# A change to a kernel

A Trainium2 kernel in Tile. Each change is traced through the code before it is run; then its result is given, and at the end why.

## The inputs

From the reference program:

~~~python
D_MODEL = 2048
BATCH = 1
SEQ = 256
DEPTH = 1
DEC_BATCH = 8
DEC_SEQ = 1
PAST_LEN = 256
PAGE_SIZE = 128
N_HEADS = 8
HEAD_DIM = 128
KV_HEADS = 2
HPG = N_HEADS // KV_HEADS
ATTN_DIM = N_HEADS * HEAD_DIM
KV_DIM = KV_HEADS * HEAD_DIM
POOL_DIM = D_MODEL - ATTN_DIM
POOL_WINDOWS = (2, 4, 8, 16)
POOL_GROUPS = len(POOL_WINDOWS)
POOL_GW = POOL_DIM // POOL_GROUPS
POOL_BUF = max(POOL_WINDOWS) - 1
N_BRANCH = 3
PROJ_DIM = ATTN_DIM + 2 * N_BRANCH * KV_DIM + N_BRANCH * N_HEADS + POOL_DIM
ROT_DIM = HEAD_DIM // 4
ROPE_THETA = 500000.0
CMP_LEN = 32
CMP_STRIDE = 16
CMP_HID = HEAD_DIM
SEL_BLOCK = 64
SEL_TOPK = 16
WINDOW = 512
WIN_QBLK = 128
SEL_QBLK = 64
D_FF = 4 * D_MODEL
EPS = 1e-6
SCALE = HEAD_DIM ** -0.5
FORCE_SCORE = 1e4
NEG_INF = -1e30
kernel_name = 'nsa_pool_hybrid_step'
_drawn_inputs = setup_inputs
def setup_inputs(seed: int = 0) -> dict:
    key = jax.random.key(seed)
    ks = jax.random.split(key, 24)
    f32 = jnp.float32
    nrm = lambda k, shape, scale: jax.random.normal(k, shape, f32) * scale
    gain = lambda k: 1.0 + 0.05 * jax.random.normal(k, (DEPTH, D_MODEL), f32)
    n_pages = PAST_LEN // PAGE_SIZE
    n_used = DEC_BATCH * n_pages
    n_phys = n_used + max(1, n_used // 4)
    wb = min(WINDOW, PAST_LEN)
    page_table = jax.random.permutation(ks[5], n_phys)[:n_used].reshape(DEC_BATCH, n_pages).astype(jnp.int32)
    return {
        'x_prompt': nrm(ks[0], (BATCH, SEQ, D_MODEL), 1.0),
        'x_sample': nrm(ks[1], (DEC_BATCH, DEC_SEQ, D_MODEL), 1.0),
        'cache_kv': nrm(ks[2], (DEPTH, n_phys, PAGE_SIZE, 4, KV_HEADS, HEAD_DIM), 1.0),
        'state_win_kv': nrm(ks[3], (DEPTH, DEC_BATCH, wb, 2, KV_HEADS, HEAD_DIM), 1.0),
        'state_pool': nrm(ks[4], (DEPTH, DEC_BATCH, POOL_BUF, POOL_DIM), 1.0),
        'page_table': page_table,
        'norm_mix_pre': gain(ks[6]),
        'w_in': nrm(ks[7], (DEPTH, D_MODEL, PROJ_DIM), D_MODEL ** -0.5),
        'cmp_pos_k': nrm(ks[8], (DEPTH, CMP_LEN, HEAD_DIM), 0.1),
        'cmp_w1_k': nrm(ks[9], (DEPTH, CMP_LEN * HEAD_DIM, CMP_HID), (CMP_LEN * HEAD_DIM) ** -0.5),
        'cmp_w2_k': nrm(ks[10], (DEPTH, CMP_HID, HEAD_DIM), CMP_HID ** -0.5),
        'cmp_pos_v': nrm(ks[11], (DEPTH, CMP_LEN, HEAD_DIM), 0.1),
        'cmp_w1_v': nrm(ks[12], (DEPTH, CMP_LEN * HEAD_DIM, CMP_HID), (CMP_LEN * HEAD_DIM) ** -0.5),
        'cmp_w2_v': nrm(ks[13], (DEPTH, CMP_HID, HEAD_DIM), CMP_HID ** -0.5),
        'pool_w': nrm(ks[14], (DEPTH, POOL_GROUPS, POOL_GW, POOL_GW), POOL_GW ** -0.5),
        'pool_scale': 0.5 + 0.1 * jax.random.normal(ks[15], (DEPTH, POOL_DIM), f32),
        'w_o': nrm(ks[16], (DEPTH, D_MODEL, D_MODEL), D_MODEL ** -0.5),
        'norm_mix_post': gain(ks[17]),
        'norm_mlp_pre': gain(ks[18]),
        'w_up': nrm(ks[19], (DEPTH, D_MODEL, D_FF), D_MODEL ** -0.5),
        'w_down': nrm(ks[20], (DEPTH, D_FF, D_MODEL), D_FF ** -0.5),
        'norm_mlp_post': gain(ks[21]),
    }
def setup_inputs(seed=0):
    import zlib
    import numpy as np
    out = dict(_drawn_inputs(seed))
    spreads = {}
    factors = {'cmp_pos_k': 8.0}
    for name, (base, spread) in spreads.items():
        noise = np.random.default_rng([zlib.crc32(name.encode()), seed]).standard_normal(out[name].shape)
        drawn = base * np.exp(spread * noise) if base else spread * noise
        out[name] = __import__('jax').numpy.asarray(drawn.astype(out[name].dtype))
    for name, factor in factors.items():
        out[name] = (out[name] * factor).astype(out[name].dtype)
    return out
~~~

## The kernel

This version passes the check below. Parts that the changes do not touch are left out, as marked.

~~~python
from contextlib import ExitStack
import numpy as np
import concourse.bass as bass
import concourse.tile as tile
from concourse import mybir
from concourse._compat import with_exitstack
F32 = mybir.dt.float32
F32R = mybir.dt.float32r
I32 = mybir.dt.int32
AF = mybir.ActivationFunctionType
ALU = mybir.AluOpType
AX = mybir.AxisListType
D = 2048
SEQ = 256
NB = 8
T = SEQ + NB
HD = 128
NH = 8
KT = D // 128
# ... lines 20 to 38 left out
NCST = _n
def _constants():
# ... lines 41 to 56 left out
    tq = np.arange(256).reshape(2, 128)
# ... lines 58 to 91 left out
def nsa_pool_step(ctx: ExitStack, tc: tile.TileContext, ins, outs):
# ... lines 93 to 95 left out
    (y_p, y_s, kv_p, kv_s, win_p, win_s, pool_p, pool_s) = outs
    ctx.enter_context(tc.manual_schedule())
    def pool(stack, name, bufs, side="left", **kw):
# ... lines 99 to 106 left out
    def pmain():
        return ps_main.tile([128, 512], F32, name="pm", tag="pm")
    def pmisc():
        return ps_misc.tile([128, 512], F32, name="px", tag="px")
    def pacc(tag):
        return ps_acc.tile([128, 512], F32, name="pa", tag=tag)
    cs = const.tile([128, NCST], F32, name="cs")
    def C(name, rows=128):
        o, w = _OFF[name]
        return cs[:rows, o:o + w]
# ... lines 117 to 119 left out
    tp = pool(tst, "tp", 2, side="right")
# ... lines 121 to 127 left out
    more = {"from": 0, "to": 0}
    def chunk(src, a, b):
        plan.append((src, a, b))
        return len(plan) - 1
    def dma_to(n):
        while done["dma"] < min(n, len(plan)):
            i = done["dma"]
            src, a, b = plan[i]
            raw = wp.tile([128, 2048], F32, name="raw", tag="raw")
            dst = raw[:, :a * b].rearrange("p (a b) -> p a b", a=a)
            if i == 0:
                for h in range(2):
                    s_ = slice(h * (a // 2), (h + 1) * (a // 2))
                    nc.sync.dma_start(dst[:, s_], src[:, s_])
            else:
# ... lines 143 to 149 stand in the diff
            _, a, b = plan[i]
            hw = a * b // 2
            r = raws[i][:, j * hw:(j + 1) * hw]
            h_ = done["conv"]
            if more["from"] <= h_ < more["to"]:
                t_ = more["tiles"][(h_ - more["from"]) // 2]
                o = 2048 * ((h_ - more["from"]) % 2)
                wh, wl = t_[:, o:o + hw], t_[:, o + 1024:o + 1024 + hw]
            else:
# ... lines 159 to 165 stand in the diff
                dma_to(i + 4)
    def mm3(out, wh, wl, xh, xl, first, last):
        nc.tensor.matmul(out, wh, xh, start=first, stop=False)
        nc.tensor.matmul(out, wh, xl, start=False, stop=False)
        nc.tensor.matmul(out, wl, xh, start=False, stop=last)
# ... lines 171 to 177 stand in the diff
            for h in range(2):
                if before:
                    before(2 * ci + h)
                hh = 2 * c + h
                conv_to(hh + 1)
                wh, wl = halves.pop(hh)
                for m in range(4):
                    s = slice(m * 128, (m + 1) * 128)
                    for k in range(2):
# ... lines 187 to 194 stand in the diff
    clock = {"now": 0, "n": 0}
    waiting = []
    def later(d, fn):
        waiting.append((clock["now"] + d, clock["n"], fn))
        clock["n"] += 1
    def tick():
        clock["now"] += 1
        due = sorted(w for w in waiting if w[0] <= clock["now"])
        waiting[:] = [w for w in waiting if w[0] > clock["now"]]
        for _, _, fn in due:
            fn()
    def flush():
        while waiting:
            tick()
    def run(main, fill=None, ratio=1.0):
        acc_ = 0.0
        for _ in main:
            tick()
            acc_ += ratio
            while fill is not None and acc_ >= 1.0:
                acc_ -= 1.0
                if next(fill, "end") == "end":
                    fill = None
    def idle(n):
        for _ in range(n):
            yield
    def chain(*gens):
        for g_ in gens:
            yield from g_
    def drain(gen):
        for _ in gen:
            pass
    def merge(a, b, na, nb):
        ea = eb = 0.0
        live = {"a": a, "b": b}
        while live:
            k = "a" if ("b" not in live or ("a" in live and ea / na <= eb / nb)) else "b"
            if next(live[k], "end") == "end":
                del live[k]
                continue
            if k == "a":
                ea += 1
            else:
                eb += 1
            yield
# ... lines 240 to 251 left out
    o_attn = [lin_plan(w_o, 0, 512 * q, list(range(8))) for q in range(4)]
    NFC = DFF // 128 // FFC
    ups, downs = [], []
# ... lines 255 to 286 left out
    ones = const.tile([128, 128], F32, name="ones")
# ... lines 288 to 333 left out
    def rstd_of(dst, src, v):
        a, b = v
        nc.vector.tensor_scalar(a, src, 1.0 / D, EPS, op0=ALU.mult, op1=ALU.add)
        nc.scalar.activation(b, a, AF.Sqrt)
        nc.vector.reciprocal(dst, b)
        nc.vector.scalar_tensor_tensor(b, dst, -0.5, dst, op0=ALU.mult, op1=ALU.mult)
        nc.vector.tensor_tensor(b, b, a, op=ALU.mult)
        nc.vector.scalar_tensor_tensor(dst, b, 1.5, dst, op0=ALU.add, op1=ALU.mult)
    rvs = const.tile([128, 2, 10], F32, name="rvs")
    def first_norm():
        nc.scalar.activation(xs_rows, xs_rows, AF.Square, accum_out=ss[:, 8:9])
        s2 = tp.tile([128, 3], F32, name="s2t", tag="s2t", bufs=1)
        nc.vector.memset(s2[:, 2:3], 1.0)
        yield
        pr2 = pmisc()
        nc.tensor.matmul(pr2[:8, 0:1], C("tok16"), ss[:, 8:9], start=True, stop=True)
        nc.vector.tensor_reduce(s2[:, 0:2], ss[:, 0:8].rearrange("p (i c) -> p i c", i=2), axis=AX.X, op=ALU.add)
        nc.vector.tensor_copy(s2[:8, 2:3], pr2[:8, 0:1])
        rstd_of(rtok, s2, (rvs[:, 0, 0:3], rvs[:, 1, 0:3]))
        nc.vector.tensor_scalar(nrtok, rtok, -1.0, None, op0=ALU.mult)
        dg = tp.tile([128, T], F32, name="dg", tag="hx", bufs=1)
        for i in range(3):
            w = 128 if i < 2 else NB
            nc.vector.tensor_scalar(dg[:, i * 128:i * 128 + w], ident[:, :w], rtok[:, i:i + 1], None, op0=ALU.mult)
        yield from idle(3)
        pr = pmisc()
        nc.tensor.matmul(pr[:, :T], ones, dg, start=True, stop=True)
# ... lines 361 to 363 left out
        nc.gpsimd.tensor_tensor(zc[:, 0:2, :], zc[:, 0:2, :], rB[:, None, :].to_broadcast([128, 2, T]), op=ALU.mult)
        nc.gpsimd.tensor_tensor(zc[:, 2:4, :], zc[:, 2:4, :], rB[:, None, :].to_broadcast([128, 2, T]), op=ALU.mult)
        yield
    zq = [zp.tile([128, 4, T], F32, name=f"zq{i}") for i in range(2)]
    zc = zp.tile([128, 4, T], F32, name="zc")
    kx = zp.tile([128, 2, 16 + T], F32, name="kx")
    zvs = zp.tile([128, 2, T], F32, name="zvs")
    zw = zp.tile([128, 4, T], F32, name="zw")
    def z_evac(dst):
        def f(m, ps):
            nc.vector.tensor_tensor(dst(m), ps[:, :T], rB, op=ALU.mult)
# ... lines 375 to 387 stand in the diff
            pages.append(nc.sync.value_load(pt_i[0:1, j:j + 1], min_val=0, max_val=cache.shape[1] - 1))
    def page_rows(dst, b, page, slot):
        nc.sync.dma_start(dst, cache[0, bass.ds(pages[2 * b + page], 1), :, slot].rearrange("o p g d -> p (o g d)"))
    gw = tp.tile([128, KT, 32], F32, name="gw", tag="gw", bufs=1)
    G = const.tile([128, 3, 24], F32, name="G")
    def gates():
        nc.vector.tensor_tensor(gw, gw, g1[:, :, None].to_broadcast([128, KT, 32]), op=ALU.mult)
# ... lines 395 to 401 left out
        gT = tp.tile([128, T], F32, name="gT", tag="sm", bufs=2)
        nc.vector.tensor_copy(gT, pgt[:, :T])
        yield
        for i, (a, n) in enumerate(((0, 128), (128, 128), (256, 8))):
# ... lines 406 to 408 left out
            nc.vector.tensor_scalar(G[:n, i, :], G[:n, i, :], 1.0, None, op0=ALU.add)
# ... lines 410 to 412 left out
    vcR = zp.tile([128, 2, 128], F32, name="vcR")
    vcP = zp.tile([16, 2, 128], F32, name="vcP")
    def split(dst_h, dst_l, src):
        nc.scalar.activation(dst_h, src, AF.Copy)
        nc.vector.tensor_tensor(dst_l, src, dst_h.bitcast(F32), op=ALU.subtract)
    def cmp_tiles():
# ... lines 419 to 446 stand in the diff
                    o = g * 256 + page * 128
                    nc.tensor.transpose(pp[:, o:o + 128], rows[:, page, g * 128:(g + 1) * 128], ident)
            o = [r[:, :, 0:256].rearrange("p r (g x) -> p g x r", g=2)[:, :, 16 * b:16 * b + 16, :] for r in (Rh, Rl)]
            split(o[0], o[1], pp.rearrange("p (g x r) -> p g x r", g=2, r=16))
            yield
    def cmp_prompt(Rh, Rl, zt):
        for g in range(2):
            c0 = 256 + 16 * g
            o = [r[:, :, c0:c0 + 16].rearrange("p r c -> p c r") for r in (Rh, Rl)]
            split(o[0], o[1], zc[:, zt + g, 0:SEQ].rearrange("p (c r) -> p c r", r=16))
            yield
    def cmp_hidden(chunks, Rh, Rl, res):
        ph = pacc("pP")
        for c in range(2):
            for h in range(2):
                hh = 2 * chunks[c] + h
                conv_to(hh + 1)
                wh, wl = halves.pop(hh)
                s = slice(c, c + NCOL)
                for k in range(8):
                    i = 8 * h + k
                    mm3(ph[:, :NCOL], wh[:, k, :], wl[:, k, :], Rh[:, i, s], Rl[:, i, s],
                        c == 0 and i == 0, c == 1 and i == 15)
                    if k == 1:
                        conv_to(hh + 2)
                    if k % 2:
                        yield
        res.append(ph)
    def cmp_out(slot, w2s, ph):
        hx = tp.tile([128, 288], F32, name="hx", tag="hx", bufs=1)
        hu = tp.tile([128, 288], F32, name="hu", tag="hu", bufs=1)
        pb = tp.tile([128, 1], F32, name="pb", tag="pb", bufs=1)
        nc.vector.tensor_copy(pb, ph[:, 288:289])
        nc.vector.tensor_scalar(hx, ph[:, :288], pb, None, op0=ALU.add)
# ... lines 481 to 512 left out
    def v_rows():
        tiles = [zvs[:, 0, :], zvs[:, 1, :], zw[:, 2, :], zw[:, 3, :]]
        for i in range(3):
            n, s = (128, slice(i * 128, (i + 1) * 128)) if i < 2 else (8, slice(SEQ, T))
            pp = pmisc()
            for m in range(4):
                nc.tensor.transpose(pp[:n, m * 128:(m + 1) * 128], tiles[m][:, s], ident)
            dst = vrows[:, i] if i < 2 else vnew
            nc.vector.tensor_copy(dst, pp[:n].rearrange("p (a d) -> p a d", a=4))
            if i < 2:
                nc.gpsimd.dma_start(kv_p[0, 0, s, 3], dst[:, 0:2, :])
                nc.gpsimd.dma_start(win_p[0, 0, s, 1], dst[:, 2:4, :])
            else:
                nc.gpsimd.dma_start(kv_s[0, :, 0, 3], dst[:, 0:2, :])
                nc.gpsimd.dma_start(win_s[0, :, 255, 1], dst[:, 2:4, :])
            yield
    def k_rows(stage):
        for which in range(2):
            if which == 0:
                tiles = [zc[:, m, :] for m in range(4)]
            else:
                tiles = [kx[:, 0, 16:], kx[:, 1, 16:], zw[:, 0, :], zw[:, 1, :]]
            for i in range(3):
                n, s = (128, slice(i * 128, (i + 1) * 128)) if i < 2 else (8, slice(SEQ, T))
                pp = pmisc()
# ... lines 538 to 560 stand in the diff
    def pool_diff(u, q):
        for cc in range(2):
            c = 2 * q + cc
            w = POOLW[c]
            uu = u[:, 2 * cc:2 * cc + 2, :]
            cur, sh = uu, 1
            while sh < w:
                nxt = tp.tile([128, 2, 272], F32, name="nxt", tag="sm", bufs=2)
                lo = 2 * sh - 1
                nc.gpsimd.tensor_tensor(nxt[:, :, lo:272], cur[:, :, lo:272], cur[:, :, lo - sh:272 - sh], op=ALU.add)
# ... lines 571 to 577 left out
            d = tp.tile([128, 2, T], F32, name="d", tag="d", bufs=1)
            nc.vector.scalar_tensor_tensor(d[:, :, SEQ:T], uu[:, :, 272:272 + NB], 1.0 / w - 1.0,
                                           pu[:, :16].rearrange("p (k b) -> p k b", k=2), op0=ALU.mult, op1=ALU.add)
            yield
            nc.vector.scalar_tensor_tensor(d[:, :, 0:SEQ], cur[:, :, 16:272], 1.0 / w, uu[:, :, 16:272],
                                           op0=ALU.mult, op1=ALU.subtract)
            nc.vector.tensor_tensor(d[:, :, 0:16], cur[:, :, 16:32],
                                    C("inv")[:, None, 16 * c:16 * c + 16].to_broadcast([128, 2, 16]), op=ALU.mult)
            nc.vector.tensor_tensor(d[:, :, 0:16], d[:, :, 0:16], uu[:, :, 16:32], op=ALU.subtract)
            dh = tp.tile([128, 2, T], F32R, name="dh", tag="s2", bufs=5)
            dl = tp.tile([128, 2, T], F32R, name="dl", tag="s2", bufs=5)
            split(dh, dl, d)
            dpart[c] = (dh, dl)
            yield
        pp = pmisc()
        for m in range(4):
            nc.tensor.transpose(pp[:23, m * 128:(m + 1) * 128], u[:, m, 16 + 241:16 + T], ident)
        so = tp.tile([128, 512], F32, name="so", tag="d", bufs=1)[:23]
        nc.vector.tensor_copy(so, pp[:23])
        nc.gpsimd.dma_start(pool_p[0, 0, :, q * 512:(q + 1) * 512], so[0:15])
        nc.gpsimd.dma_start(pool_s[0, :, 14, q * 512:(q + 1) * 512], so[15:23])
        yield
    def pool_map(ch, q):
        for cc in range(2):
            c = 2 * q + cc
            hh = 2 * ch + cc
            conv_to(hh + 1)
            wh, wl = halves.pop(hh)
            dh, dl = dpart[c]
            for e in range(2):
                ps = pmain()
                for k in range(2):
                    s = slice(e * 128, (e + 1) * 128)
                    mm3(ps[:, :T], wh[:, k, s], wl[:, k, s], dh[:, k, :], dl[:, k, :], k == 0, k == 1)
                j = 2 * c + e
                def evac(j=j, ps=ps):
                    nc.scalar.activation(cc_hi[:, 8 + j, :], ps[:, :T], AF.Copy, scale=gsc[:, j:j + 1])
                    nc.vector.scalar_tensor_tensor(cc_lo[:, 8 + j, :], ps[:, :T], gsc[:, j:j + 1],
                                                   cc_hi[:, 8 + j, :].bitcast(F32), op0=ALU.mult, op1=ALU.subtract)
                later(1, evac)
                if e == 0:
                    conv_to(hh + 2)
                yield
    def scores(g, i, st):
        w = 128 * (i + 1)
        qs = slice(i * 128, (i + 1) * 128)
        mask = C("mk1") if i else C("mk0")
        eS = ap1.tile([128, 4, 272], F32, name="eS", tag="es", bufs=4)[:, :, :16 + w]
        den = ap1.tile([128, 12], F32, name="den", tag="den")
        nmx = ap1.tile([128, 12], F32, name="nmx", tag="nmx")
        st.update(eS=eS, den=den)
        def expo(e, j):
            s4 = slice(4 * j, 4 * j + 4)
            nc.vector.tensor_reduce(nmx[:, s4], e, axis=AX.X, op=ALU.max, negate=True)
# ... lines 632 to 646 stand in the diff
                st.update(eW=eW)
            hb = min(4, 512 // width)
            hb = 2 if hb == 3 else hb
            for h0 in range(0, 4, hb):
                pS = pmisc()
                pv = pS[:, :hb * width].rearrange("p (h k) -> p h k", h=hb)
                for h in range(hb):
                    nc.tensor.matmul(pv[:, h, :], zq[g][:, h0 + h, qs], kmat, start=True, stop=True)
                nc.vector.tensor_tensor(e[:, h0:h0 + hb, :], pv, mk[:, None, :].to_broadcast([128, hb, width]),
# ... lines 656 to 664 stand in the diff
                yield
        yield from idle(3 if i else 1)
        nc.vector.tensor_reduce(den[:, 0:4], eS[:, :, 0:16], axis=AX.X, op=ALU.add)
        nc.vector.tensor_scalar(den, den, 1e-30, None, op0=ALU.max)
        nc.vector.reciprocal(den, den)
        nc.vector.tensor_tensor(den.rearrange("p (b h) -> p b h", b=3), den.rearrange("p (b h) -> p b h", b=3),
                                G[:, i, 12 * g:12 * g + 12].rearrange("p (h b) -> p b h", b=3), op=ALU.mult)
        for j, e in enumerate((eS[:, :, 0:16], eS[:, :, 16:], eW)):
            eng = nc.gpsimd if j == 2 else nc.vector
            eng.tensor_tensor(e, e, den[:, 4 * j:4 * j + 4, None].to_broadcast([128, 4, e.shape[2]]), op=ALU.mult)
        yield from idle(2)
    def values(g, i, st):
        qs = slice(i * 128, (i + 1) * 128)
        eS, eW = st["eS"], st["eW"]
        parts = [(eS[:, :, 0:16], 16, vcP[:, g, :])]
        for k in range(i + 1):
            parts.append((eS[:, :, 16 + 128 * k:144 + 128 * k], 128, vrows[:, k, g, :]))
        for k in range(i + 1):
            parts.append((eW[:, :, 128 * k:128 * k + 128], 128, vrows[:, k, 2 + g, :]))
        po = pacc("pP")
        n = len(parts)
        pend = None
        def pv(j, pT):
            _, kw, lhsT = parts[j]
            nc.tensor.matmul(po, lhsT, pT[:kw], start=j == 0, stop=j == n - 1)
        for j, (e, kw, _) in enumerate(parts):
            pp = pmisc()
            for h in range(4):
                nc.tensor.transpose(pp[:kw, h * 128:(h + 1) * 128], e[:, h, :], ident)
            pT = ap1.tile([128, 512], F32, name="pT", tag="pT", bufs=4)
            nc.scalar.activation(pT[:kw], pp[:kw], AF.Copy)
            yield
            if pend is not None:
                pv(*pend)
                yield
# ... lines 700 to 706 stand in the diff
        for i in range(2):
            st = {}
            a = scores(g, i, st)
# ... lines 710 to 716 stand in the diff
        def load():
            n, b = divmod(len(loaded), NB)
            if n == 0:
                r = ap.tile([128, 4, 256], F32, name="rows", tag="rows", bufs=3)
                for page in range(2):
                    page_rows(r[:, page, :], b, page, 2)
                nc.sync.dma_start(r[:, 2:4, :], st_win[0, b, :, 0].rearrange("(c p) g d -> p c (g d)", p=128))
                loaded.append(r)
            elif n < 3:
                c = n - 1
                r = ap.tile([128, 4, 256], F32, name="rows", tag="rows", bufs=3)
                for k in range(2):
                    page_rows(r[:, 2 * k, :], b + k, c, 3)
                    nc.sync.dma_start(r[:, 2 * k + 1, :],
                                      st_win[0, b + k, c * 128:(c + 1) * 128, 1].rearrange("p g d -> p (g d)"))
                loaded.extend((r, r))
        for _ in range(2):
            load()
        qs = ap.tile([128, 64], F32, name="qs", tag="qs", bufs=1)
        for g in range(2):
            nc.vector.tensor_copy(qs[:, 32 * g:32 * g + 32].rearrange("p (b h) -> p b h", b=8),
                                  zq[g][:, :, SEQ:T].rearrange("p h b -> p b h"))
        nc.vector.tensor_copy(qm.rearrange("p g (b c) -> p g b c", c=36)[:, :, :, 0:4],
                              qs.rearrange("p (g b h) -> p g b h", g=2, b=8))
# ... lines 741 to 743 left out
        nc.vector.tensor_tensor(gr[:, 0, :], pw_[:, :24], C("gsel"), op=ALU.mult)
        nc.vector.tensor_tensor(gr[:, 1, :], pw_[:, :24], C("gselc"), op=ALU.mult)
        gs = ap.tile([128, 2], F32, name="gs", tag="gs", bufs=1)
        nc.vector.tensor_reduce(gs, gr, axis=AX.X, op=ALU.add)
# ... lines 748 to 758 left out
        pS = pmisc()
# ... lines 760 to 764 left out
        pS = pacc("pS")
# ... lines 766 to 771 left out
        for b in range(NB):
            load()
            r = loaded[b]
            for br in range(2):
                pp = pmisc()
# ... lines 777 to 789 left out
            if b == 1:
                pp = pmisc()
                for i in range(2):
                    nc.tensor.transpose(pp[:, i * 64:(i + 1) * 64], ec[:, i * 128:(i + 1) * 128], ident[:64, :64])
                ect = ap.tile([128, 2, 64], F32, name="ect", tag="ect", bufs=1)
                nc.vector.tensor_copy(ect, pp[:, :128].rearrange("p (a r) -> p a r", a=2))
# ... lines 796 to 805 left out
        for br in range(2):
            for g in range(2):
                p0 = 32 * (2 * br + g)
                nc.tensor.matmul(pN[p0:p0 + 32, 0:8], qs[:, 32 * g:32 * g + 32],
                                 zw[:, g, SEQ:T] if br else kx[:, g, 16 + SEQ:], start=True, stop=True)
        es = ap.tile([128, T], F32, name="es_s", tag="es_s", bufs=1)
        nc.scalar.activation(es[:, 0:256], pS[:, 0:256], AF.Copy)
        nc.vector.tensor_tensor(es[:, 256:T], pN[:, 0:8], C("smask"), op=ALU.add)
        yield
        yield from soft(es, 128, 0)
        yield from idle(2)
        pp = pmisc()
        for c in range(2):
            nc.tensor.transpose(pp[:, c * 128:(c + 1) * 128], es[:, c * 128:(c + 1) * 128], ident)
        nc.tensor.transpose(pp[:8, 256:384], es[:, 256:T], ident)
        pts = ap1.tile([128, 384], F32, name="pts", tag="pT", bufs=4)
        nc.vector.tensor_copy(pts[:, 0:256], pp[:, 0:256])
# ... lines 823 to 828 stand in the diff
            yield
            for b in range(NB):
                if b % 2 == 0:
                    load()
                r = loaded[NB * (1 + c) + b]
                for br in range(2):
# ... lines 835 to 850 left out
        split(cc_hi[:, 0:8, SEQ:T], cc_lo[:, 0:8, SEQ:T], pf[:, :64].rearrange("p (h b) -> p h b", h=8))
        yield
    u = [None, None]
    def u_tile(q):
        def f(m):
            if m == 0:
                u[q] = tp.tile([128, 4, 16 + T], F32, name="u", tag="u", bufs=1)
# ... lines 858 to 862 left out
            x_transposes(h + 2)
            x_parts(h + 2)
        if h in (2, 4, 6, 7):
            x_squares((h - 1) // 2)
    def start_loads():
        load_pages()
# ... lines 869 to 874 stand in the diff
    def rope_quantum(v):
        rope(v)
        yield
    run(linear(z_kvc, h_hi, h_lo, raw_evac, before=z_first), chain(idle(20), start_loads()), 1.0)
    R = cmp_tiles()
    fill = chain(first_norm(), rope_quantum(zc[:32, 0:2, :]), cmp_rows(0, pes[0], *R), cmp_prompt(*R, 0))
    run(linear(z_kvs, h_hi, h_lo, z_evac(lambda m: kx[:, m, 16:] if m < 2 else zvs[:, m - 2, :])), fill, 0.95)
    drain(fill)
    rope(kx[:32, :, 16:])
    res = []
    run(cmp_hidden(ck, *R, res))
    R = cmp_tiles()
    fill = chain(cmp_out(0, w2t[0], res[0]), cmp_rows(1, pes[1], *R), cmp_prompt(*R, 2), gates())
    run(linear(z_kvw, h_hi, h_lo, z_evac(lambda m: zw[:, m, :])), fill, 0.75)
    rope(zw[:32, 0:2, :])
    fill = chain(fill, v_rows())
    run(linear(z_u0, h_hi, h_lo, z_evac(u_tile(0))), fill, 0.6)
    drain(fill)
    res = []
    run(cmp_hidden(cv, *R, res))
    cc_hi = big.tile([128, KT, T], F32R, name="cc_hi", tag="C0")
    cc_lo = big.tile([128, KT, T], F32R, name="cc_lo", tag="C1")
    fill = chain(cmp_out(1, w2t[1], res[0]), pool_diff(u[0], 0))
    run(linear(z_u1, h_hi, h_lo, z_evac(u_tile(1))), fill, 0.85)
    drain(fill)
    run(pool_map(p_0, 0))
    fill = chain(idle(2), pool_diff(u[1], 1))
# ... lines 902 to 916 stand in the diff
    ap = pool(ast, "ap", 2, side="right")
    qm = ap.tile([128, 2, 288], F32, name="qm", tag="qm", bufs=1)
# ... lines 919 to 924 stand in the diff
        return f
    def last_values():
        yield from carry.pop()
    fill = merge(chain(fill, prompt_attn(1), last_values()), sample_attn(), 54, 56)
    run(chain(*[linear(o_pool[q], cc_hi, cc_lo, o_first(q)) for q in range(4)]), fill, 1.6)
    drain(fill)
    nc.scalar.activation(warm[:, 0:1], warm[:, 1:2], AF.Sqrt)
    ast.close()
    tq = pool(ctx, "tq", 3)
# ... lines 934 to 936 left out
    def new_acc(tag):
        a = tq.tile([128, T], F32, name="acc", tag=tag, bufs=1)
        nc.gpsimd.memset(a, 0.0)
        return a
    def square(src):
        sq = tq.tile([128, T], F32, name="sq", tag="sq", bufs=4)
        nc.scalar.activation(sq, src, AF.Square)
        return sq
    def accumulate(a, sq):
        nc.gpsimd.tensor_tensor(a, a, sq, op=ALU.add)
    acc0, acc1 = new_acc("acc0"), new_acc("acc1")
    last = {"sq": []}
    def o_evac(q):
        def f(m, ps):
            j = 4 * q + m
            nc.vector.tensor_tensor(mT[:, j, :], mT[:, j, :], ps[:, :T], op=ALU.add)
            def sq():
                t_ = square(mT[:, j, :])
                if j < KT - 3:
                    later(1, lambda: accumulate(acc0, t_))
                else:
# ... lines 958 to 992 stand in the diff
    rB2 = pr2[:, :T]
    steps = {}
    def h2_step(s):
        if s < KT:
            t_ = tq.tile([128, T], F32, name="t_", tag="t_")
            nc.vector.scalar_tensor_tensor(t_, mT[:, s, :], g2[:, s:s + 1], rB2, op0=ALU.mult, op1=ALU.mult)
            eng = nc.vector if s < 2 or s % 2 else nc.gpsimd
            eng.tensor_tensor(xT[:, s, :], xT[:, s, :], t_, op=ALU.add)
        k = s - 1
        if 0 <= k < KT:
            nc.scalar.activation(h2h[:, k, :], xT[:, k, :], AF.Copy, scale=g3[:, k:k + 1])
            steps[k] = square(xT[:, k, :])
        k = s - 2
        if 0 <= k < KT:
            nc.vector.scalar_tensor_tensor(h2l[:, k, :], xT[:, k, :], g3[:, k:k + 1],
                                           h2h[:, k, :].bitcast(F32), op0=ALU.mult, op1=ALU.subtract)
            accumulate(acc1, steps.pop(k))
    m2 = mp.tile([128, KT, T], F32, name="m2", tag="M")
    rB3 = const.tile([128, T], F32, name="rB3", tag="rB")
    def h2_before(j):
        if j == 0:
            for s_ in range(6):
                h2_step(s_)
        for s_ in (2 * j + 6, 2 * j + 7):
# ... lines 1017 to 1023 stand in the diff
    def y_rows():
        yp = pool(ctx, "yp", 1, side="right")
        rows["y"] = yp.tile([128, 2, D], F32, name="yrow")
        rows["o"] = yp.tile([128, 2, D], F32, name="orow")
        for kt in range(0, KT, 2):
            pp = pmisc()
            for k in range(2):
                for i in range(2):
                    nc.tensor.transpose(pp[:, i * 256 + k * 128:i * 256 + (k + 1) * 128],
                                        xT[:, kt + k, i * 128:(i + 1) * 128], ident)
            nc.vector.tensor_copy(rows["y"][:, :, kt * 128:(kt + 2) * 128], pp.rearrange("p (i c) -> p i c", i=2))
            yield
    def shift_rows():
        n = 255 * 512 // 16
        for b in range(NB):
            o = [bass.AP(tensor=t.tensor, offset=t.offset + (b * 256 + r0) * 512, ap=[[n, 16], [1, n]])
                 for t, r0 in ((win_s, 0), (st_win, 1))]
# ... lines 1041 to 1048 left out
    def out_rows():
        while True:
            if todo:
                j = todo.pop(0)
                pp = pmisc()
                for i in range(2):
                    nc.tensor.transpose(pp[:, i * 128:(i + 1) * 128], m2[:, j, i * 128:(i + 1) * 128], ident)
                nc.scalar.activation(rows["o"][:, :, j * 128:(j + 1) * 128],
                                     pp[:, :256].rearrange("p (i c) -> p i c", i=2), AF.Copy)
            yield
    for fc in range(NFC):
        ah = big.tile([128, FFC, T], F32R, name="ah", tag="C0")
        al = big.tile([128, FFC, T], F32R, name="al", tag="C1")
        def a_evac(q):
            def f(m, ps):
                j = 4 * q + m
                t_ = tq.tile([128, T], F32, name="t_", tag="t_")
                nc.vector.scalar_tensor_tensor(t_, ps[:, :T], 0.0, rB3, op0=ALU.max, op1=ALU.mult)
                def parts():
                    sq = square(t_)
                    nc.scalar.activation(ah[:, j, :], sq, AF.Copy)
                    later(1, lambda: nc.vector.tensor_tensor(al[:, j, :], sq, ah[:, j, :].bitcast(F32),
                                                             op=ALU.subtract))
                later(1, parts)
            return f
        fill = None
# ... lines 1075 to 1081 stand in the diff
                fill = shift_rows()
            run(linear(ups[fc][q], h2h, h2l, a_evac(q), before=h2_before if first else None), fill,
                1.0 if first else 0.26)
        if fc == LAST:
            acc2 = new_acc("acc0")
            last["sq"] = []
        def d_evac(q):
            def f(m, ps):
# ... lines 1090 to 1093 left out
                nc.vector.tensor_tensor(m2[:, j, :], m2[:, j, :], ps[:, :T], op=ALU.add)
                if fc == LAST:
                    def sq():
# ... lines 1097 to 1099 left out
                        else:
                            last["sq"].append(t_)
                        def gain():
                            nc.vector.tensor_scalar(m2[:, j, :], m2[:, j, :], g4[:, j:j + 1], None, op0=ALU.mult)
                            later(2, lambda: todo.append(j))
                        later(1, gain)
                    later(1, sq)
            return f
        rows_fill = out_rows()
        for q in range(4):
            run(linear(downs[fc][q], ah, al, d_evac(q)), rows_fill if fc == LAST else fill, 0.3)
            if q == 0:
                flush()
    flush()
    pr = pacc("pP")
    parts = (acc2, *last["sq"])
# ... lines 1116 to 1128 left out
    pp = pmisc()
# ... lines 1130 to 1149 left out
def kernel(**inputs):
# ... lines 1151 to 1154 left out
    for name in _INS:
        a = np.ascontiguousarray(inputs[name])
        arrays[f"in_{name}"] = a
        ins.append(nc.dram_tensor(f"in_{name}", a.shape, mybir.dt.from_np(a.dtype), kind="ExternalInput").ap())
    arrays["in_const"] = _constants()
    ins.append(nc.dram_tensor("in_const", (128, NCST), F32, kind="ExternalInput").ap())
    for i, shape in enumerate(_OUTS):
        outs.append(nc.dram_tensor(f"out_{i}", shape, F32, kind="ExternalOutput").ap())
# ... lines 1163 to 1166 left out
~~~

## The check

Each version is built for the chip and then run in the instruction-level simulator with its race detector on. The run must end, and the outputs must be finite and agree with the reference within bounds. A version can fail by a data race, a semaphore race, a deadlock, NaN or inf, wrong values, a read of memory that it has not written, or a refusal by the build. The simulator fills memory that was never written with NaN and refuses most reads of bytes that still belong to an earlier tile. Tile gives a tile its slot at its first write; tiles of one tag take their slots in the order in which the code first writes them, while other ready work may be reordered; a deadlock over slots is found when the kernel is built.

## Change 1, to the kernel above

~~~diff
--- before.py
+++ after.py
@@ -143,7 +143,7 @@
                 nc.sync.dma_start(dst, src)
             raws[i] = raw
             done["dma"] += 1
-    def conv_to(h):
+    def conv_to(h, held=None):
         while done["conv"] <= min(h, 2 * len(plan) - 1):
             i, j = divmod(done["conv"], 2)
             dma_to(i + 1)
@@ -159,7 +159,12 @@
                 wh = wp.tile([128, 1024], F32R, name="wh", tag="wh")[:, :hw]
                 wl = wp.tile([128, 1024], F32R, name="wl", tag="wl")[:, :hw]
             nc.scalar.activation(wh, r, AF.Copy)
-            nc.vector.tensor_tensor(wl, r, wh.bitcast(F32), op=ALU.subtract)
+            def low(wl=wl, r=r, wh=wh):
+                nc.vector.tensor_tensor(wl, r, wh.bitcast(F32), op=ALU.subtract)
+            if held is None:
+                low()
+            else:
+                held.append(low)
             halves[done["conv"]] = (wh.rearrange("p (a b) -> p a b", b=b), wl.rearrange("p (a b) -> p a b", b=b))
             done["conv"] += 1
             if j == 1:
@@ -171,7 +176,7 @@
     def lin_plan(w, row0, col0, order):
         return [(chunk(w[0, row0 + k * 128:row0 + k * 128 + 512, col0:col0 + 512].rearrange("(k p) f -> p k f", p=128),
                        4, 512), k) for k in order[::4]]
-    def linear(chunks, xh, xl, evac, before=None, ahead=True):
+    def linear(chunks, xh, xl, evac, before=None, held=None):
         ps = [pmain() for _ in range(4)]
         n = len(chunks)
         for ci, (c, k0) in enumerate(chunks):
@@ -187,8 +192,8 @@
                         kk = k0 + 2 * h + k
                         mm3(ps[m][:, :T], wh[:, k, s], wl[:, k, s], xh[:, kk, :], xl[:, kk, :],
                             ci == 0 and h == 0 and k == 0, ci == n - 1 and h == 1 and k == 1)
-                    if m == 0 and (ahead or ci < n - 1 or h == 0):
-                        conv_to(hh + 2)
+                    if m == 0:
+                        conv_to(hh + 2, held if ci == n - 1 and h == 1 else None)
                     if ci == n - 1 and h == 1:
                         evac(m, ps[m])
                     yield
@@ -375,13 +380,13 @@
         return f
     half_swap = list(range(16, 32)) + list(range(16))
     cosb, sinb = C("cos", 32), C("sin", 32)
-    def rope(v, sw=None):
+    def rope(v, sw=None, eng=nc.gpsimd):
         if sw is None:
             sw = tp.tile([128, 2, T], F32, name="sw", tag="sm", bufs=2)[:32]
         nc.vector.stream_shuffle(sw, v, half_swap)
-        nc.gpsimd.tensor_tensor(sw, sw, sinb[:, None, :].to_broadcast([32, 2, T]), op=ALU.mult)
+        eng.tensor_tensor(sw, sw, sinb[:, None, :].to_broadcast([32, 2, T]), op=ALU.mult)
         nc.vector.tensor_tensor(v, v, cosb[:, None, :].to_broadcast([32, 2, T]), op=ALU.mult)
-        nc.gpsimd.tensor_tensor(v, v, sw, op=ALU.add)
+        eng.tensor_tensor(v, v, sw, op=ALU.add)
     pages = []
     def load_pages():
         for j in range(16):
@@ -419,28 +424,28 @@
         Rh = big.tile([128, 16, RC], F32R, name="Rh", tag="C0")
         Rl = big.tile([128, 16, RC], F32R, name="Rl", tag="C1")
         return Rh, Rl
+    cmp_loaded = ([], [])
+    def cmp_load(slot):
+        b = len(cmp_loaded[slot])
+        if b < NB:
+            rows = tp.tile([128, 2, 256], F32, name="rows", tag="s2", bufs=5)
+            for page in range(2):
+                page_rows(rows[:, page, :], b, page, slot)
+            cmp_loaded[slot].append(rows)
     def cmp_rows(slot, pe, Rh, Rl):
         nc.gpsimd.memset(Rh[:, :, NCOL:RC].bitcast(F32), 0.0)
         nc.gpsimd.memset(Rl[:, :, NCOL:RC].bitcast(F32), 0.0)
-        loaded = []
-        def load():
-            b = len(loaded)
-            if b < NB:
-                rows = tp.tile([128, 2, 256], F32, name="rows", tag="s2", bufs=5)
-                for page in range(2):
-                    page_rows(rows[:, page, :], b, page, slot)
-                loaded.append(rows)
-        for _ in range(4):
-            load()
-        yield from idle(6)
+        while len(cmp_loaded[slot]) < 4:
+            cmp_load(slot)
+        yield from idle(6 if slot else 2)
         pp = pmisc()
         nc.tensor.transpose(pp[:, :32], pe, ident[:32, :32])
         o = [r[:, :, 288:290].rearrange("p r h -> p h r") for r in (Rh, Rl)]
         split(o[0], o[1], pp[:, :32].rearrange("p (h r) -> p h r", h=2))
         yield
         for b in range(NB):
-            load()
-            rows = loaded[b]
+            cmp_load(slot)
+            rows = cmp_loaded[slot][b]
             pp = pmisc()
             for g in range(2):
                 for page in range(2):
@@ -538,23 +543,20 @@
                 for m in range(4):
                     nc.tensor.transpose(pp[:n, m * 128:(m + 1) * 128], tiles[m][:, s], ident)
                 so = stage()
-                if i == 1:
-                    nc.vector.tensor_copy(so[:n], pp[:n])
-                else:
-                    nc.scalar.activation(so[:n], pp[:n], AF.Copy)
+                nc.scalar.activation(so[:n], pp[:n], AF.Copy)
                 v = so[:n].rearrange("p (s g d) -> p s g d", s=2, g=2)
                 if i < 2:
                     if which == 0:
-                        nc.gpsimd.dma_start(kv_p[0, 0, s, 0:2], v)
+                        nc.sync.dma_start(kv_p[0, 0, s, 0:2], v)
                     else:
-                        nc.gpsimd.dma_start(kv_p[0, 0, s, 2], v[:, 0])
-                        nc.gpsimd.dma_start(win_p[0, 0, s, 0], v[:, 1])
+                        nc.sync.dma_start(kv_p[0, 0, s, 2], v[:, 0])
+                        nc.sync.dma_start(win_p[0, 0, s, 0], v[:, 1])
                 else:
                     if which == 0:
-                        nc.gpsimd.dma_start(kv_s[0, :, 0, 0:2], v)
+                        nc.sync.dma_start(kv_s[0, :, 0, 0:2], v)
                     else:
-                        nc.gpsimd.dma_start(kv_s[0, :, 0, 2], v[:, 0])
-                        nc.gpsimd.dma_start(win_s[0, :, 255, 0], v[:, 1])
+                        nc.sync.dma_start(kv_s[0, :, 0, 2], v[:, 0])
+                        nc.sync.dma_start(win_s[0, :, 255, 0], v[:, 1])
                 yield
     sp = tp.tile([128, 1024], F32, name="sp", tag="sp", bufs=1)
     dpart = {}
@@ -632,15 +634,15 @@
             nc.vector.tensor_scalar(nmx[:, s4], nmx[:, s4], 1e29, SCALE if j else 1.0, op0=ALU.min, op1=ALU.mult)
             if j == 0:
                 nc.vector.tensor_tensor(e, e, nmx[:, s4, None].to_broadcast([128, 4, 16]), op=ALU.add)
-            def ex():
+            def ex(part):
                 if j == 0:
                     nc.scalar.activation(e, e, AF.Exp, scale=SCALE)
                     return
-                for h in range(4):
+                for h in (2 * part, 2 * part + 1):
                     c = 4 * j + h
                     nc.scalar.activation(e[:, h, :], e[:, h, :], AF.Exp, bias=nmx[:, c:c + 1], scale=SCALE,
                                          accum_out=den[:, c:c + 1])
-            return ex
+            return [lambda: ex(0), lambda: ex(1)][:2 if j else 1]
         for e, kmat, width, mk in ((eS, kx[:, g, 0:16 + w], 16 + w, mask), (None, zw[:, g, 0:w], w, mask[:, 16:])):
             if e is None:
                 e = eW = ap1.tile([128, 4, 256], F32, name="eW", tag="es", bufs=4)[:, :, :w]
@@ -656,9 +658,9 @@
                                         op=ALU.add)
                 yield
             if e is eS:
-                fs = [expo(e[:, :, 0:16], 0), expo(e[:, :, 16:], 1)]
+                fs = expo(e[:, :, 0:16], 0) + expo(e[:, :, 16:], 1)
             else:
-                fs = [expo(e, 2)]
+                fs = expo(e, 2)
             yield
             for f in fs:
                 f()
@@ -700,7 +702,9 @@
             pend = (j, pT)
         pv(*pend)
         o = po.rearrange("p (h t) -> p h t", h=4)
-        split(cc_hi[:, 4 * g:4 * g + 4, qs], cc_lo[:, 4 * g:4 * g + 4, qs], o)
+        nc.vector.tensor_copy(cc_hi[:, 4 * g:4 * g + 4, qs], o)
+        nc.vector.tensor_tensor(cc_lo[:, 4 * g:4 * g + 4, qs], o, cc_hi[:, 4 * g:4 * g + 4, qs].bitcast(F32),
+                                op=ALU.subtract)
         yield
     carry = []
     def prompt_attn(g):
@@ -710,7 +714,7 @@
             if not carry:
                 yield from a
             else:
-                yield from merge(a, carry.pop(), 14 if i else 10, 10 if not i else 6)
+                yield from merge(a if i else chain(idle(5), a), carry.pop(), 16, 12 if not i else 7)
             carry.append(values(g, i, st))
     def sample_attn():
         loaded = []
@@ -823,6 +827,8 @@
         nc.vector.tensor_copy(pts[:8, 256:384], pp[:8, 256:384])
         ptn = pts[:8, 256:384]
         po = pacc("pS")
+        load()
+        load()
         for c in range(2):
             nc.vector.tensor_copy(ptm.rearrange("p a (b c) -> p a b c", c=36)[:, :, :, 0:4],
                                   pts[:, c * 128:(c + 1) * 128].rearrange("p (a b h) -> p a b h", a=4, b=8))
@@ -869,6 +875,8 @@
         nc.gpsimd.memset(gw, 0.0)
         nc.sync.dma_start(gw[:, :, 0:24], w_in[0, :, 2560:2584].rearrange("(k p) f -> p k f", p=128))
         nc.sync.dma_start(sp[:120], st_pool.rearrange("o b j c -> (o b j) c"))
+        for _ in range(4):
+            cmp_load(0)
         yield
     def raw_evac(m, ps):
         nc.vector.tensor_copy(zc[:, m, :], ps[:, :T])
@@ -902,15 +910,13 @@
     run(linear(z_q0, h_hi, h_lo, z_evac(lambda m: zq[0][:, m, :])), fill, 0.5)
     drain(fill)
     run(pool_map(p_1, 1))
-    for k in range(2):
-        rope(zq[0][:32, 2 * k:2 * k + 2, :])
+    rope(zq[0][:32, 0:2, :], eng=nc.vector)
+    rope(zq[0][:32, 2:4, :])
     flush()
     tst.close()
     ap1 = pool(ast, "ap1", 2, side="right")
-    fill = chain(idle(4), prompt_attn(0))
+    fill = chain(idle(7), prompt_attn(0))
     run(linear(z_q1, h_hi, h_lo, z_evac(lambda m: zq[1][:, m, :])), fill, 1.4)
-    for k in range(2):
-        rope(zq[1][:32, 2 * k:2 * k + 2, :], ap1.tile([128, 2, T], F32, name="sw", tag="sw", bufs=1)[:32])
     hst.close()
     mp = pool(ctx, "mp", 1)
     mT = mp.tile([128, KT, T], F32, name="mT", tag="M")
@@ -919,6 +925,8 @@
     nc.gpsimd.memset(qm, 0.0)
     ptm = ap.tile([128, 4, 288], F32, name="ptm", tag="ptm", bufs=1)
     nc.gpsimd.memset(ptm, 0.0)
+    for k, eng in enumerate((nc.vector, nc.gpsimd)):
+        rope(zq[1][:32, 2 * k:2 * k + 2, :], ap.tile([128, 2, T], F32, name="sw", tag="sw", bufs=1)[:32], eng)
     def o_first(q):
         def f(m, ps):
             nc.scalar.activation(mT[:, 4 * q + m, :], ps[:, :T], AF.Copy)
@@ -958,35 +966,50 @@
                     last["sq"].append(t_)
             later(1, sq)
         return f
-    def feature_norm(parts, b1, b2):
-        for i, a in enumerate((0, 128, T - 128)):
+    def feature_norm(parts, banks, b2, gap=0):
+        cols = [b[:, i:i + 1] for i, b in enumerate(banks)]
+        if len(banks) > 1:
             for k, p in enumerate(parts):
-                nc.tensor.matmul(b1[:, i:i + 1], p[:, a:a + 128], ones[:, 0:1], start=k == 0, stop=k == len(parts) - 1)
+                for o, a in zip(cols, (0, 128, T - 128)):
+                    nc.tensor.matmul(o, p[:, a:a + 128], ones[:, 0:1], start=k == 0, stop=k == len(parts) - 1)
+        else:
+            cols = [banks[0][:, i:i + 1] for i in range(3)]
+            for o, a in zip(cols, (0, 128, T - 128)):
+                for k, p in enumerate(parts):
+                    nc.tensor.matmul(o, p[:, a:a + 128], ones[:, 0:1], start=k == 0, stop=k == len(parts) - 1)
         r = tq.tile([128, 3], F32, name="r", tag="r3")
-        rstd_of(r, b1[:, 0:3], (rvs[:, 0, 0:3], rvs[:, 1, 0:3]))
+        if len(banks) > 1:
+            r0 = tq.tile([128, 3], F32, name="r0", tag="r3")
+            for i, o in enumerate(cols):
+                nc.vector.tensor_copy(r0[:, i:i + 1], o)
+            rstd_of(r, r0, (rvs[:, 0, 0:3], rvs[:, 1, 0:3]))
+        else:
+            rstd_of(r, banks[0][:, 0:3], (rvs[:, 0, 0:3], rvs[:, 1, 0:3]))
         dg = tq.tile([128, T], F32, name="t_", tag="t_")
         for i in range(3):
             w = 128 if i < 2 else NB
             nc.vector.tensor_scalar(dg[:, i * 128:i * 128 + w], ident[:, 128 - w:], r[:, i:i + 1], None, op0=ALU.mult)
         yield
+        yield from idle(gap)
         nc.tensor.matmul(b2[:, :T], ones, dg, start=True, stop=True)
         yield
-    run(chain(*[linear(o_attn[q], cc_hi, cc_lo, o_evac(q), ahead=q < 3) for q in range(4)]))
-    more["from"] = 2 * ups[0][0][0][0] + 3
+    held = []
+    run(chain(*[linear(o_attn[q], cc_hi, cc_lo, o_evac(q), held=held if q == 3 else None) for q in range(4)]))
+    more["from"] = 2 * ups[0][0][0][0] + 2
     more["to"] = more["from"] + 4
     more["tiles"] = [big.tile([128, 4096], F32R, name=f"xc{i}", tag=f"C{i}") for i in range(2)]
     fill = k_rows(lambda: tq.tile([128, 2, T], F32, name="so", tag="so").rearrange("p a b -> p (a b)")[:, :512])
+    flush()
+    for low in held:
+        low()
     next(fill)
-    tick()
     next(fill)
-    flush()
-    conv_to(more["from"])
     pr2 = pacc("pP")
-    norm = feature_norm((acc0, *last["sq"]), pacc("pS"), pr2)
+    norm = feature_norm((acc0, *last["sq"]), [pmain() for _ in range(3)], pr2)
     next(norm)
     next(fill)
     next(fill)
-    conv_to(more["from"] + 2)
+    conv_to(more["from"])
     drain(norm)
     drain(fill)
     zst.close()
@@ -1017,7 +1040,7 @@
             h2_step(s_)
     def second_norm():
         p2 = pacc("pP")
-        yield from feature_norm((acc1,), pacc("pS"), p2)
+        yield from feature_norm((acc1,), [pacc("pS")], p2, 2)
         nc.vector.tensor_copy(rB3, p2[:, :T])
         yield
     rows = {}
@@ -1075,7 +1098,7 @@
         for q in range(FFC // 4):
             first = fc == 0 and q == 0
             if first:
-                fill = chain(idle(25), second_norm())
+                fill = chain(idle(23), second_norm())
             if fc == 0 and q == 1:
                 fill = y_rows()
             if fc == 1 and q == 0:
~~~

### Trace

1. The hunks in diff order.
 - `conv_to` gains `held`, which defers the `wl` subtraction (tags raw, wh, wl).
 - `linear` swaps `ahead` for `held`.
 - `rope` gains `eng`.
 - `cmp_load` is lifted out of `cmp_rows` (tag s2, 5 slots). `start_loads` calls it 4 times.
 - `k_rows` evacuates on ScalarE and stores from the sync queue.
 - `expo` returns a list of closures.
 - `values` splits on VectorE.
 - The merge counts and idles change.
 - `sample_attn` gains two `load()` calls (tag rows, 3 slots).
 - The two zq[1] ropes move after `ap` opens.
 - `feature_norm` takes a list of banks, and the tail around `more` is reordered.

2. Held conversion. Let u be the first `ups` chunk, following the last o_attn chunk c = u-1 (the plan lines are left out; the old `from` of 2u+3 agrees with this). In the last chunk, h=0 calls `conv_to(2c+2)` with held None, so half 2u is complete. At h=1, `conv_to(2c+3)` runs with `held`, so half 2u+1 gets wh now and wl later. done["conv"] becomes 2u+2, which equals the new `more["from"]`. Does any code pop 2u+1 before its low half exists? `for low in held: low()` follows the flush, and the first pop of it is in the ups linear. The default arguments `wl=wl, r=r, wh=wh` bind the right tiles. No other wl is first written in between, because later halves go to `xc`. That closes.

3. Raw slot of the held half. At j==1 `dma_to(i + 4)` issues raw i+3 before `low` reads raw i in the code. The pool size is left out. With 4 slots nothing waits. With 3, the sync DMA waits for `low`, which needs only wh and raw i and sits behind evacuations on VectorE that need no later sync DMA. No cycle arises.

4. `xc` range. Halves 2u+2 to 2u+5 give tile index 0,0,1,1 with o = 0, 2048, 0, 2048; the last slice ends at 2048+1024+1024 = 4096, the tile width. `conv_to(more["from"])` converts only 2u+2 early; the rest come through `conv_to(hh + 2)`. `ah`/`al` (C0, C1) are first written after the evacuation in half 2u+7, when every reader of `xc` has been issued. Fine.

5. `feature_norm`, first call. Three pm banks hold columns 0, 1, 2 in separate tiles. The k-outer loop opens three groups at once, for which the Trainium skill (PSUM) warns that a start flag clears a whole bank × quadrant. Is a group erased? Each group has its own bank, so no. Operands are [128,128] by [128,1]. All three columns of r0 are copied before `rstd_of` reads them, on VectorE, from one PSUM input each. The offset T-128=136 puts the 8 tail tokens on rows 120–127, matching `ident[:, 128 - w:]`. The o_attn pm tiles are evacuated by then, and the next linear reuses slots after the r0 copies.

6. Second call: one pS bank, so the else branch, with groups one after the other. Is rB3 written before it is read? Idle takes fill steps 1–23; step 24 sums acc1, 25–26 are the gap, 27 is the matmul and 28 copies rB3. The first evacuation is in main step 29, and fill 28 follows main step 28. acc1's last accumulate is in `h2_before(5)`, issued at main step 21, before step 24. Both orders hold.

7. cmp loads. `start_loads` runs `load_pages()` first, so `pages` is full. At idle(20) it starts on fill step 21 of 32, so it completes. `cmp_rows(0)` finds 4 tiles; trip b=0 loads tile 4, filling 5 slots; b=1 loads tile 5 after tile 0's transposes; b=3 loads the last tile, and later trips load none. For slot 1 the list is empty and fills to 4. Each list is separate. Other users of s2 shown (`dh`, `dl`) come later.

8. `sample_attn` loads, by hand. Two initial loads and eight in the loop: through b=5 there are 8 entries; b=6 makes tile 8 (entries 8, 9), b=7 makes tile 9 (10, 11). The added first load is tile 10 in tile 7's slot, already read. The second is tile 11: tiles 8, 9, 10 are live, so it must wait for tile 8, whose reads come later in the code, at c=0, b=0 and 1. At b=0 the third load, tile 12, waits for tile 9 (b=2, 3). Is that a cycle over slots?

9. Follow the wait. The DMAs of tiles 11 and 12 block only the sync queue; the reads of tile 8 are on TensorE and need ptm from VectorE, with no sync DMA behind tile 11. Between them stand a yield or so of linear and prompt work. Could a linear matmul ahead of them need a raw DMA queued behind tile 11? `dma_to(i + 4)` puts newly queued raws three chunks ahead, roughly 16 main steps before conversion. Tile 12 frees up after b=3, tile 13 after b=5, tile 14 after b=7, tile 15 in c=1 at b=1. At ratio 1.6 shared with the prompt fill, four trips of at most one yield (the per-trip lines are left out) cost at most about five main steps. So the lookahead covers the stall, and tag order 11, 12, 13 stays the code's order. The count ends at 24 entries, and `n < 3` stops further loads. Ready work on the other engines passes the blocked DMA, so this delays but does not lock, unless allocation is strictly global code order.

10. `expo`: `e` and `j` are parameters, so the lambdas bind per call. `[:2 if j else 1]` gives one closure for j=0, two otherwise; for j=1 and j=2 heads 0–1 and 2–3 cover den columns 4 to 11 before `nc.vector.reciprocal(den, den)`. The loop yields more often, and merge drains both sides regardless of counts. es has 4 slots for two pairs, enough.

11. `values`: VectorE copies PSUM fp32 into cc_hi as F32R, then subtracts its bitcast. One PSUM input each, SBUF outputs. VectorE already writes F32R in `dl`; whether the copy rounds as ScalarE's did rests on output conversion, on which the Trainium skill does not say more. Precision should not move.

12. Ropes. On VectorE, sw, sinb and v all start at partition 0, so the quadrant hang described by the Trainium skill (VectorE) has no case. The sw slot moves from ap1 to ap with equal bytes and bufs=1; the second shuffle waits for the first add. Readers of zq[1] (`prompt_attn(1)`, `qs`) come after, when the generators run.

13. `k_rows`: six yields, four taken plus a drain before `zst.close()`. The sync stores touch win_s row 255, while `shift_rows` writes rows 0–254. Disjoint.

14. Weighing. No certain fault appears. The riskiest new access is the load of tile 11 into a 3-slot tag with tile 8 unread; it closes because tile 8's readers do not depend on the sync queue behind it, given `dma_to(i + 4)`'s lookahead. A build-time slot deadlock there is the main residual danger. The forecast is that the version passes.

Verdict before the run: it passes the check (chance of passing: 66 in 100).

### Result

The version passed the check.

## Why change 1 passed

A near version read memory that it had not written, or went out of bounds:

~~~text
RuntimeError: Attempt to read data for sbuf tensor rB3_4659 (id: 472) accessed memory that's potentially conflicting with
  - rB_165 (line 336, id: 31)
~~~

From that version to this one:

~~~diff
--- before.py
+++ after.py
@@ -1041,5 +1041,5 @@
     def second_norm():
         p2 = pacc("pP")
-        yield from feature_norm((acc1,), [pacc("pS")], p2, 4)
+        yield from feature_norm((acc1,), [pacc("pS")], p2, 2)
         nc.vector.tensor_copy(rB3, p2[:, :T])
         yield
@@ -1099,5 +1099,5 @@
             first = fc == 0 and q == 0
             if first:
-                fill = chain(idle(25), second_norm())
+                fill = chain(idle(23), second_norm())
             if fc == 0 and q == 1:
                 fill = y_rows()
~~~

The place that could most easily have broken is the first read of `rB3`. `a_evac` reads it at once, and the first `linear` of the MLP has 4 chunks × 2 halves × 4 m = 32 main steps with evacuations at steps 29 to 32. `run` advances `main` before `fill`, so with ratio 1.0 the copy must be issued by fill step 28.

Here `idle(23)` takes steps 1 to 23, the sums and `dg` fall on 24, `idle(gap)` with gap 2 on 25 and 26, the `ones` matmul on 27, and `nc.vector.tensor_copy(rB3, p2[:, :T])` on 28. That is the last step allowed, with none in hand.

In the near version `idle(25)` and gap 4 put the sums on 26, the matmul on 31 and the copy on 32. The evacuations of main steps 29 to 32 all stood before it in the code. The message fits: the read of `rB3` met bytes that still belonged to `rB`, since `rB3` shares tag `rB` and had not been written. By count, either edit alone would have put the copy at step 30, still too late (not run).

The deciding rule comes from the code's generator order and the stated check: a tile takes its slot at its first write, and a read issued before that write finds the earlier tile.

On a chip. No chip run of this version is shown, and a pass in the simulator leaves that open.

The trace in hindsight. The forecast was right. Step 6 decided it: its counts of 24, 25–26, 27, 28 and main step 29 recount exactly, though step 14 ranked another access as riskier. One false number, in step 9: "three chunks ahead, roughly 16 main steps before conversion". `dma_to(i + 4)` queues raw i+3 at half (i, 1); its first half is converted five halves later, which is 20 main steps. The margin is larger, so the conclusion stands. Step 9's at most one yield per trip rests on left-out lines, step 2's chunk order on left-out plan lines, step 3's `raw` slots on the left-out pool. The result settles, for the build and the simulator, the doubt over a slot deadlock at tile 11 and the precision doubt of step 11.

To carry over. When a change alters idle counts or adds a gap in a filler generator that writes a tile the main loop reads, count fill steps to the write and main steps to the first read, including which of the two `run` advances first.
